# A change to a kernel

A Trainium2 kernel in raw Bass. Each change is traced through the code before it is run; then its result is given, and at the end why.

## The inputs

From the reference program:

~~~python
D_MODEL = 2048
BATCH = 1
SEQ = 256
DEPTH = 1
BRANCH_WIDTH = 1024
N_BRANCHES = 3
BLOCK_Q = 128
NORM_EPS = 1e-6
DA_HEADS = 8
DA_HEAD_DIM = 64
DA_V_DIM = 2 * DA_HEAD_DIM
ML_HEADS = 4
ML_QK_DIM = 128
ML_V_DIM = 256
ML_CONV = 4
ML_CHUNK = 64
ML_QK_WIDTH = 2 * ML_HEADS * ML_QK_DIM
DSA_HEADS = 8
DSA_LATENT = 256
DSA_V_DIM = 128
IDX_HEADS = 16
IDX_DIM = 64
IDX_TOPK_MAX = 256
IN_SPLITS = (
    DA_HEADS * 2 * DA_HEAD_DIM,
    DA_HEADS * 2 * DA_HEAD_DIM,
    DA_HEADS * DA_V_DIM,
    BRANCH_WIDTH,
    ML_QK_WIDTH,
    ML_HEADS * ML_V_DIM,
    2 * ML_HEADS,
    BRANCH_WIDTH,
    BRANCH_WIDTH,
    DSA_HEADS * DSA_LATENT,
    DSA_LATENT,
    IDX_HEADS * IDX_DIM,
    IDX_DIM,
    IDX_HEADS,
    BRANCH_WIDTH,
    N_BRANCHES * D_MODEL,
)
N_IN = sum(IN_SPLITS)
kernel_name = "hybrid_diffattn_mlstm_dsa_gated"
_drawn_inputs = setup_inputs
def setup_inputs(seed: int = 0) -> dict:
    key = jax.random.key(seed)
    ks = jax.random.split(key, 16)
    nrm = jax.random.normal
    f32 = jnp.float32
    x = nrm(ks[0], (BATCH, SEQ, D_MODEL), f32)
    pre_norm_g = 1.0 + 0.02 * nrm(ks[1], (DEPTH, D_MODEL), f32)
    w_in = nrm(ks[2], (DEPTH, D_MODEL, N_IN), f32) * (D_MODEL ** -0.5)
    da_lambda = 0.1 * nrm(ks[3], (DEPTH, 4, DA_HEAD_DIM), f32)
    da_norm_g = 1.0 + 0.02 * nrm(ks[4], (DEPTH, DA_V_DIM), f32)
    ml_conv_w = nrm(ks[5], (DEPTH, ML_CONV, ML_QK_WIDTH), f32) * (ML_CONV ** -0.5)
    ml_conv_b = 0.02 * nrm(ks[6], (DEPTH, ML_QK_WIDTH), f32)
    base = jnp.stack([jnp.zeros((ML_HEADS,), f32), jnp.linspace(3.0, 6.0, ML_HEADS, dtype=f32)])
    ml_gate_b = base[None] + 0.1 * nrm(ks[7], (DEPTH, 2, ML_HEADS), f32)
    ml_norm_g = 1.0 + 0.02 * nrm(ks[8], (DEPTH, ML_V_DIM), f32)
    dsa_kv_norm_g = 1.0 + 0.02 * nrm(ks[9], (DEPTH, DSA_LATENT), f32)
    dsa_ik_norm_g = 1.0 + 0.02 * nrm(ks[10], (DEPTH, IDX_DIM), f32)
    dsa_w_uv = nrm(ks[11], (DEPTH, DSA_HEADS, DSA_LATENT, DSA_V_DIM), f32) * (DSA_LATENT ** -0.5)
    w_branch = nrm(ks[12], (DEPTH, N_BRANCHES, BRANCH_WIDTH, D_MODEL), f32) * (BRANCH_WIDTH ** -0.5)
    w_out = nrm(ks[13], (DEPTH, D_MODEL, D_MODEL), f32) * (D_MODEL ** -0.5)
    post_norm_g = 1.0 + 0.02 * nrm(ks[14], (DEPTH, D_MODEL), f32)
    return {"x": x, "pre_norm_g": pre_norm_g, "w_in": w_in, "da_lambda": da_lambda,
            "da_norm_g": da_norm_g, "ml_conv_w": ml_conv_w, "ml_conv_b": ml_conv_b,
            "ml_gate_b": ml_gate_b, "ml_norm_g": ml_norm_g, "dsa_kv_norm_g": dsa_kv_norm_g,
            "dsa_ik_norm_g": dsa_ik_norm_g, "dsa_w_uv": dsa_w_uv, "w_branch": w_branch,
            "w_out": w_out, "post_norm_g": post_norm_g}
def setup_inputs(seed=0):
    import zlib
    import numpy as np
    out = dict(_drawn_inputs(seed))
    spreads = {}
    factors = {'da_lambda': 8.0,
     'da_norm_g': 4.81,
     'ml_conv_b': 8.0,
     'ml_norm_g': 7.666,
     'dsa_kv_norm_g': 8.0,
     'dsa_ik_norm_g': 3.815,
     'post_norm_g': 3.942}
    for name, (base, spread) in spreads.items():
        noise = np.random.default_rng([zlib.crc32(name.encode()), seed]).standard_normal(out[name].shape)
        drawn = base * np.exp(spread * noise) if base else spread * noise
        out[name] = __import__('jax').numpy.asarray(drawn.astype(out[name].dtype))
    for name, factor in factors.items():
        out[name] = (out[name] * factor).astype(out[name].dtype)
    return out
~~~

## The kernel

This version passes the check below. Parts that the changes do not touch are left out, as marked.

~~~python
import math
from contextlib import ExitStack
import concourse.bass as bass
from concourse import mybir
F32 = mybir.dt.float32
F32R = mybir.dt.float32r
ALU = mybir.AluOpType
ACT = mybir.ActivationFunctionType
AX = mybir.AxisListType
P = 128
D_MODEL = 2048
SEQ = 256
TILES = SEQ // P
KT = D_MODEL // P
WIDTH = 1024
YT = WIDTH // P
BRANCHES = 3
EPS = 1e-6
LAM_INIT = 0.8 - 0.6 * math.exp(0.0)
DA_HEADS, DA_DIM, DA_V = 8, 64, 128
ML_HEADS, ML_QK, ML_V, ML_CONV = 4, 128, 256, 4
DSA_HEADS, DSA_LATENT, DSA_V = 8, 256, 128
IDX_HEADS, IDX_DIM, TOPK = 16, 64, SEQ // 4
COL_A = 0
COL_ML_QKV = 4096
COL_ML_IF = 6144
COL_ML_OZ = 6152
COL_DSA_Q = 8200
COL_DSA_KV = 10248
COL_IQ = 10504
COL_IK = 11528
COL_DSA_Z = 11608
COL_GATES = 12632
KV0, IK0, IW0, IF0, SMALL = 0, 256, 320, 336, 344
X_LOADS = 8
X_COLS = D_MODEL // X_LOADS
GROUP = 512
UNIT_KT = 2
RING = 4
AHEAD = 4
FULL_UNITS = KT // UNIT_KT
HALF_UNITS = YT // UNIT_KT
IDX_TURNS = 2
IQ_TURN = 2
LATE = SEQ - TOPK
MASKED = -1e38
TAKEN = -3e38
class Part:
    def __init__(self, unit0, group0, turns, units, groups):
        self.unit0, self.group0, self.turns, self.units, self.groups = unit0, group0, turns, units, groups
    def unit(self, i, k):
        return i * self.units + (self.unit0 + k)
    def group(self, i, k):
        return i * self.groups + (self.group0 + k)
    def next(self, turns, units, groups):
        return Part(self.unit0 + self.turns * self.units, self.group0 + self.turns * self.groups,
                    turns, units, groups)
PA0 = Part(0, 0, 1, 2 * FULL_UNITS, 2)
PS = PA0.next(1, FULL_UNITS, 1)
PA1 = PS.next(1, 2 * FULL_UNITS, 2)
PA = PA1.next(2, 2 * FULL_UNITS, 2)
PB = PA.next(4, 2 * FULL_UNITS, 2)
PC = PB.next(4, 2 * FULL_UNITS, 2)
PAIR_UNITS = FULL_UNITS + HALF_UNITS
PP = [PC.next(4, PAIR_UNITS, 2)]
PV = PP[0].next(1, 2, 2)
PP.append(PV.next(4, PAIR_UNITS, 2))
PP.append(PP[1].next(4, PAIR_UNITS, 2))
PO = PP[2].next(1, 4 * FULL_UNITS, 4)
ALL_UNITS = PO.unit0 + PO.units
LAST_KEPT = RING
def landed_count(part, i, k):
    use = (part.unit0 + k) // RING
    small0, small1 = PS.unit0 // RING, PA1.unit0 // RING
    small_uses = min(max(use + 1 - small0, 0), small1 - small0)
    return i * (16 * part.units // RING) + (16 * (use + 1) + 32 * small_uses)
def unit_width(part, k):
    return SMALL if PS.unit0 <= part.unit0 + k < PA1.unit0 else GROUP
class Steps:
    def __init__(self, engine, sem):
        self.engine, self.sem, self.base, self.k, self.per, self.i = engine, sem, 0, 0, 0, 0
    def enter(self, i, per):
        self.base, self.i, self.per, self.k = self.base + self.k, i, per, 0
    def leave(self, turns):
        assert self.k == self.per, (self.k, self.per)
        self.base, self.k, self.per, self.i = self.base + turns * self.per, 0, 0, 0
    def step(self, instruction):
        self.k += 1
        instruction.then_inc(self.sem, 1)
        self.engine.wait_ge(self.sem, self.i * self.per + (self.base + self.k))
def build(nc, x, pre_norm_g, w_in, da_lambda, da_norm_g, ml_conv_w, ml_conv_b, ml_gate_b, ml_norm_g,
          dsa_kv_norm_g, dsa_ik_norm_g, dsa_w_uv, w_branch, w_out, post_norm_g, out):
    with ExitStack() as ctx:
        def sb(name, shape, dt=F32):
            return ctx.enter_context(nc.sbuf_tensor(name, shape, dt))
        def sem(name):
            return ctx.enter_context(nc.semaphore(name))
        xboth = sb("xboth", [P, KT, 2, SEQ], F32R)
        xhi, xlo = xboth[:, :, 0, :], xboth[:, :, 1, :]
        raw = sb("raw", [P, RING, UNIT_KT, GROUP])
        whi = sb("whi", [P, RING, UNIT_KT, GROUP], F32R)
        wlo = sb("wlo", [P, RING, UNIT_KT, GROUP], F32R)
# ... lines 103 to 111 left out
        ident = sb("ident", [P, P])
# ... lines 113 to 116 left out
        cols = sb("cols", [P, 56])
# ... lines 118 to 147 left out
        def view(base, at, *shape):
            n = 1
            for s in shape:
                n *= s
            flat = base[:, at:at + n]
            if len(shape) == 2:
                return flat.rearrange("p (a b) -> p a b", a=shape[0])
            if len(shape) == 3:
                return flat.rearrange("p (a b c) -> p a b c", a=shape[0], b=shape[1])
            return flat
# ... lines 158 to 188 left out
        rows_g = ya_blk[0:KT, 0, 0:P]
# ... lines 190 to 202 left out
        out_sb = area0[:, :, 0:D_MODEL]
        x_again = area0[:, :, D_MODEL:2 * D_MODEL]
        post_g = area1[:, 0, D_MODEL:2 * D_MODEL]
        stream = [[ctx.enter_context(nc.psum_tensor(f"stream{g}{t}", [P, GROUP], F32)) for t in range(TILES)]
                  for g in range(2)]
        M = [ctx.enter_context(nc.psum_tensor(f"mixer{n}", [P, GROUP], F32)) for n in range(4)]
        x_banks = [M[1], M[2], M[3], stream[1][0], stream[1][1], M[0], M[1], M[2]]
        def out_pair(g):
            return (PP[2].group0 + g) % 2
        iq_group0 = PC.group0 + 2 * IQ_TURN
        iq_banks = [stream[(iq_group0 + j // 2) % 2][j % 2] for j in range(4)]
        x_landed = [sem(f"x_landed{n}") for n in range(X_LOADS)]
        rows_landed, g_landed = sem("rows_landed"), sem("g_landed")
        consts_landed = sem("consts_landed")
        half_landed, half_whi, half_wlo = sem("half_landed"), sem("half_whi"), sem("half_wlo")
        raw_landed = [sem(f"raw_landed{n}") for n in range(RING)]
        uv_landed = sem("uv_landed")
        end_landed = sem("end_landed")
        stored = sem("stored")
        whi_ready = sem("whi_ready")
        wlo_ready = sem("wlo_ready")
# ... lines 224 to 229 left out
        rstdx_ready, x_turned = sem("rstdx_ready"), sem("x_turned")
        xhi_ready, xlo_ready = sem("xhi_ready"), sem("xlo_ready")
# ... lines 232 to 265 left out
        ROW_OUT = D_MODEL // GROUP
# ... lines 267 to 273 left out
        def _(sp):
            def load_group(units, part, i, k0, source, col, ahead=False, waited=False):
                for u in range(units):
                    k = k0 + u
                    slot = (part.unit0 + k) % RING
                    if not (waited and u == 0):
                        sp.wait_ge(wlo_ready, part.unit(i, k) - RING + 1 + (ahead and u == units - 1))
                    sp.dma_start(raw[:, slot, :, :],
                                 source[:, UNIT_KT * u:UNIT_KT * (u + 1), bass.ds(col, GROUP)]
                                 ).then_inc(raw_landed[slot], 16)
            def load_small(u):
                slot = (PS.unit0 + u) % RING
                sp.wait_ge(wlo_ready, PS.unit(0, u) - RING + 1)
                for at, col, n in ((KV0, COL_DSA_KV, DSA_LATENT), (IK0, COL_IK, IDX_DIM + IDX_HEADS),
                                   (IF0, COL_ML_IF, 2 * ML_HEADS)):
                    sp.dma_start(raw[:, slot, :, at:at + n],
                                 w_in_d[:, UNIT_KT * u:UNIT_KT * (u + 1), col:col + n]
                                 ).then_inc(raw_landed[slot], 16)
            def load_x(n):
                part_of_x = slice(n * X_COLS, (n + 1) * X_COLS)
                sp.dma_start(x_sb[:, :, part_of_x], x_d[:, :, part_of_x]).then_inc(x_landed[n], 16)
            def load_first(u):
                if u >= RING:
                    sp.wait_ge(wlo_ready, u - RING + 1)
                for j in range(UNIT_KT) if u == 0 else (slice(None),):
                    sp.dma_start(raw[:, u % RING, j, :],
                                 w_in_d[:, UNIT_KT * u:UNIT_KT * (u + 1), COL_A:COL_A + GROUP][:, j, :]
                                 ).then_inc(half_landed if u == 0 and j == 0 else raw_landed[u % RING], 16)
            sp.dma_start(rows_g[:, :], pre_norm_g[0].rearrange("(b d) -> b d", d=P)).then_inc(g_landed, 16)
            for u in range(FULL_UNITS):
                load_x(u)
                load_first(u)
            sp.dma_start(rows[0:32, :], ml_conv_w[0].rearrange("j (b d) -> (j b) d", d=P)).then_inc(rows_landed, 16)
            sp.dma_start(rows[32:40, :], ml_conv_b[0].rearrange("(b d) -> b d", d=P)).then_inc(rows_landed, 16)
            load_group(FULL_UNITS, PA0, 0, FULL_UNITS, w_in_d, COL_A + GROUP)
            for to, of in ((lam_in[:, :, :].rearrange("p a b -> p (a b)"), da_lambda[0].rearrange("a b -> (a b)")),
                           (da_g[:, :], da_norm_g[0]), (ml_g[:, :], ml_norm_g[0]), (kv_g[:, :], dsa_kv_norm_g[0]),
                           (ik_g[:, :], dsa_ik_norm_g[0]), (gate_b[:, :], ml_gate_b[0].rearrange("a b -> (a b)"))):
                sp.dma_start(to, of.partition_broadcast(P)).then_inc(consts_landed, 16)
            for u in range(FULL_UNITS):
                load_small(u)
# ... lines 315 to 330 left out
            for b in range(BRANCHES):
                if b == 1:
                    for g in range(2):
                        slot = (PV.unit0 + g) % RING
                        sp.wait_ge(wlo_ready, PV.unit0 + g - RING + 1)
                        for c in range(2):
                            if c == 1:
                                sp.wait_ge(uv_landed, 16 * (g + 1))
                            sp.dma_start(raw[:, slot, c, :].rearrange("p (h v) -> p h v", v=P),
                                         dsa_w_uv[0, 4 * g:4 * g + 4, c * P:(c + 1) * P].rearrange("h p v -> p h v")
                                         ).then_inc(raw_landed[slot] if c else uv_landed, 16)
                with sp.Fori(0, PP[b].turns) as i:
                    load_group(FULL_UNITS, PP[b], i, 0, w_in_d, i * GROUP + (COL_GATES + b * D_MODEL), ahead=True)
                    load_group(HALF_UNITS, PP[b], i, FULL_UNITS, w_branch_d[b], i * GROUP, waited=True)
            sp.wait_ge(y_psum, 8)
            for t in range(TILES):
                sp.dma_start(x_again[:, t, :], x_d[:, t, :]).then_inc(end_landed, 16)
            sp.dma_start(post_g, post_norm_g[0].partition_broadcast(P)).then_inc(end_landed, 16)
            for g in range(ROW_OUT):
                load_group(FULL_UNITS, PO, 0, g * FULL_UNITS, w_out_d, g * GROUP)
            for t in range(TILES):
                for g in range(ROW_OUT):
                    columns = slice(g * GROUP, (g + 1) * GROUP)
                    sp.wait_ge(y_dve, t * ROW_OUT + g + 1)
                    sp.dma_start(out_d[:, t, columns], out_sb[:, t, columns]).then_inc(stored, 16)
            sp.wait_ge(stored, 16 * TILES * ROW_OUT)
        @block.gpsimd
        def _(pool):
# ... lines 359 to 380 left out
            def fetch_da(at, n):
                nc.gpsimd.tensor_copy((da_q, da_k, da_v)[n], area0[:, :, bass.ds(at + n * WIDTH, P)]
                                      ).then_inc(da_v_fetched if n == 2 else da_fetched, 1)
            def put_da(at):
                nc.gpsimd.tensor_tensor(da_sq, da_o, da_o, ALU.mult).then_inc(da_pool, 1)
                nc.gpsimd.tensor_copy(area0[:, :, bass.ds(at, P)], da_o).then_inc(da_pool, 1)
# ... lines 387 to 424 left out
            def fetch_iw(at):
                nc.gpsimd.tensor_copy(iw_pair, small[:, :, bass.ds(at, 2)]).then_inc(iw_fetched, 1)
# ... lines 427 to 438 left out
        def _(act):
            def round_unit(part, i, k):
                n = k + AHEAD
                slot = (part.unit0 + n) % RING
                width = unit_width(part, n)
                act.wait_ge(raw_landed[slot], landed_count(part, i, n))
                if part.unit0 + n >= RING:
                    act.wait_ge(units_done, part.unit(i, n) - RING + 1)
                nc.scalar.activation(whi[:, slot, :, 0:width], raw[:, slot, :, 0:width], ACT.Copy
                                     ).then_inc(whi_ready, 1)
            def take_group(part, i, k_end, bank_pair, to, width=GROUP):
                act.wait_ge(units_done, part.unit(i, k_end))
                for t in range(TILES):
                    nc.scalar.activation(to[t], stream[bank_pair][t][:, 0:width], ACT.Copy, scale=rstdx[:, t:t + 1]
                                         ).then_inc(banks_free, 1)
            act.wait_ge(cols_turned, 1)
            nc.scalar.activation(cols[:, 40:56], M[0][:, 0:KT], ACT.Copy).then_inc(cols_ready, 1)
            act.wait_ge(cols_ready, 1)
            for b in range(8):
                act.wait_ge(x_turned, b + 1)
                for k in range(2 * b, 2 * b + 2):
                    nc.scalar.activation(xhi[:, k, :], x_banks[b][:, (k % 2) * SEQ:(k % 2 + 1) * SEQ], ACT.Copy,
                                         scale=cols[:, 40 + k:41 + k]).then_inc(xhi_ready, 1)
                if b == 0:
                    for j in range(UNIT_KT):
                        act.wait_ge(raw_landed[0] if j else half_landed, 16)
                        nc.scalar.activation(whi[:, 0, j, :], raw[:, 0, j, :], ACT.Copy
                                             ).then_inc(whi_ready if j else half_whi, 1)
                else:
                    round_unit(PA0, 0, b - AHEAD)
            def square_x(t):
                nc.scalar.activation(area1[:, t, 0:D_MODEL], x_sb[:, t, :], ACT.Square,
                                     accum_out=ssx[:, t:t + 1]).then_inc(ssx_ready, 1)
            def take_da(part, i, g, of_turn):
                take_group(part, i, (g + 1) * FULL_UNITS, (part.group0 + g) % 2,
                           [area0[:, t, bass.ds(i * 2 * GROUP + (of_turn * 2 + g) * GROUP, GROUP)]
                            for t in range(TILES)])
# ... lines 476 to 509 left out
            act.wait_ge(conv_turned, 1)
            nc.scalar.activation(cols[:, 0:40], M[3][:, 0:40], ACT.Copy).then_inc(cols_ready, 1)
            act.wait_ge(prep_turned, 1)
            nc.scalar.activation(cT, M[0][:, :].rearrange("p (c s) -> p c s", c=2), ACT.Copy).then_inc(prep_copied, 1)
            act.wait_ge(prep_turned, 2)
            nc.scalar.activation(ikT, M[1][:, 0:SEQ], ACT.Copy).then_inc(prep_copied, 1)
            act.wait_ge(row_ready, 2)
            nc.scalar.activation(row_c, row_c, ACT.Exp, scale=-1.0).then_inc(row_act, 1)
            with act.Fori(0, PB.turns) as i:
                for s in range(2):
                    h = i * 2 + s
                    for u in range(FULL_UNITS):
                        round_unit(PB, i, s * FULL_UNITS + u)
                        if u == 1:
# ... lines 524 to 526 left out
                            nc.scalar.activation(da_sig, area0[:, :, bass.ds(h * P + 3 * WIDTH, P)], ACT.Tanh,
                                                 scale=0.5).then_inc(da_tz, 1)
                        if u == 3:
                            act.wait_ge(da_negmax, h * 2 + 2)
# ... lines 531 to 536 left out
                        if u == 6:
                            act.wait_ge(da_aT_psum, h + 1)
                            nc.scalar.activation(da_aT, M[3][:, 0:3 * P], ACT.Copy).then_inc(da_aT_ready, 1)
                    take_group(PB, i, (s + 1) * FULL_UNITS, (PB.group0 + s) % 2,
                               [area1[:, t, bass.ds(i * 2 * GROUP + s * GROUP, GROUP)] for t in range(TILES)])
# ... lines 542 to 553 left out
            def mlstm_turn(i, take):
                for v in range(2 * FULL_UNITS):
                    round_unit(PC, i, v)
                    if v == 1:
                        act.wait_ge(ml_T_psum, i + 1)
                        nc.scalar.activation(ml_xT[:, :, ML_CONV - 1:], M[0][:, :].rearrange("p (a s) -> p a s", a=2),
                                             ACT.Copy).then_inc(ml_xT_ready, 1)
                    if v == 4:
                        act.wait_ge(ml_conv, i + 1)
                        nc.scalar.activation(ml_sT, ml_cT, ACT.Tanh, scale=0.5).then_inc(ml_ts, 1)
                        act.wait_ge(ml_arg, i * 2 + 2)
                        nc.scalar.activation(ml_E, ml_E, ACT.Exp).then_inc(ml_exp, 1)
                    if v == 11:
                        act.wait_ge(ml_gated, i + 1)
                        nc.scalar.activation(ml_to, area1[:, :, bass.ds(i * ML_V + 2 * WIDTH, ML_V)], ACT.Tanh,
                                             scale=0.5).then_inc(ml_toz, 1)
                        nc.scalar.activation(ml_tz, area1[:, :, bass.ds(i * ML_V + 3 * WIDTH, ML_V)], ACT.Tanh,
                                             scale=0.5).then_inc(ml_toz, 1)
                    if v == 3:
                        act.wait_ge(ya_psum, i + 1)
                        nc.scalar.activation(yhi[:, bass.ds(i * 2, 2), :],
                                             M[2][:, :].rearrange("p (k s) -> p k s", k=2), ACT.Copy
                                             ).then_inc(yhi_ready, 1)
                    if take and v in (FULL_UNITS - 1, 2 * FULL_UNITS - 1):
                        g = v // FULL_UNITS
                        take_group(PC, i, (g + 1) * FULL_UNITS, (PC.group0 + g) % 2,
                                   [area0[:, t, bass.ds(i * 2 * GROUP + g * GROUP, GROUP)] for t in range(TILES)])
# ... lines 581 to 586 left out
            def gates(part, i, n0):
                act.wait_ge(units_done, part.unit(i, FULL_UNITS))
                act.wait_ge(prod_ready, i * 2 + (2 * n0 + 2))
                for t in range(TILES):
                    nc.scalar.activation(sig[:, t, :], stream[part.group0 % 2][t][:, :], ACT.Tanh,
                                         scale=half_rstdx[:, t:t + 1]).then_inc(gate_tanh, 1)
# ... lines 593 to 612 left out
            def turn_y(n):
                for b in range(4):
                    act.wait_ge(y_psum, 4 * n + b + 1)
                    nc.scalar.activation(yhi[:, 2 * b:2 * b + 2, :], M[b][:, :].rearrange("p (k s) -> p k s", k=2),
                                         ACT.Copy).then_inc(yhi_ready, 1)
# ... lines 618 to 625 left out
            with act.Fori(0, PP[1].turns) as i:
                for v in range(PAIR_UNITS):
# ... lines 628 to 634 left out
                    if u == 2:
# ... lines 636 to 641 left out
                        nc.scalar.activation(dsa_sig, area0[:, :, bass.ds(h * P + 3 * WIDTH, P)], ACT.Tanh,
                                             scale=0.5).then_inc(dsa_tz, 1)
                    if u == 3:
                        act.wait_ge(dsa_pT_psum, h + 1)
                        nc.scalar.activation(dsa_pT, M[2][:, 0:3 * P], ACT.Copy).then_inc(dsa_pT_ready, 1)
                    if v == FULL_UNITS - 1:
                        gates(PP[1], i, 4)
            act.wait_ge(units_done, PP[2].unit0)
            turn_y(1)
            def merged_high(b):
                act.wait_ge(merged_psum, b + 1)
                nc.scalar.activation(xhi[:, 2 * b:2 * b + 2, :], M[b % 4][:, :].rearrange("p (k s) -> p k s", k=2),
                                     ACT.Copy).then_inc(merged_hi, 1)
            with act.Fori(0, PP[2].turns - 1) as i:
                for v in range(PAIR_UNITS):
# ... lines 657 to 688 left out
        def _(dve):
            steps = Steps(dve, dve_step)
            def split_unit(part, i, k):
                n = k + AHEAD
                slot = (part.unit0 + n) % RING
                width = unit_width(part, n)
                dve.wait_ge(whi_ready, part.unit(i, n) + 1)
                nc.vector.tensor_tensor(wlo[:, slot, :, 0:width], raw[:, slot, :, 0:width],
                                        whi[:, slot, :, 0:width].bitcast(F32), ALU.subtract).then_inc(wlo_ready, 1)
            nc.vector.memset(spare[0], 0.0).then_inc(banks_free, 4)
            nc.vector.memset(spare[1], 0.0).then_inc(da_o_out, 1)
            nc.vector.memset(spare[2], 0.0).then_inc(ml_h_ready, 2)
            nc.vector.memset(spare[3], 0.0).then_inc(ml_gated, 1)
            nc.vector.memset(spare[4], 0.0).then_inc(ylo_ready, 1)
            nc.vector.memset(spare[6], 0.0).then_inc(dsa_y, 1)
            nc.vector.memset(spare[7], 0.0).then_inc(gate_tanh, 2)
            nc.vector.memset(spare[8], 0.0).then_inc(prod_ready, 2)
            steps.step(nc.vector.memset(one, 1.0))
            dve.wait_ge(cols_ready, 1)
            for b in range(8):
                dve.wait_ge(xhi_ready, 2 * b + 2)
                for k in range(2 * b, 2 * b + 2):
                    nc.vector.scalar_tensor_tensor(xlo[:, k, :], x_banks[b][:, (k % 2) * SEQ:(k % 2 + 1) * SEQ],
                                                   cols[:, 40 + k:41 + k], xhi[:, k, :].bitcast(F32),
                                                   ALU.mult, ALU.subtract).then_inc(xlo_ready, 1)
                if b == 0:
                    for j in range(UNIT_KT):
                        dve.wait_ge(whi_ready if j else half_whi, 1)
                        nc.vector.tensor_tensor(wlo[:, 0, j, :], raw[:, 0, j, :], whi[:, 0, j, :].bitcast(F32),
                                                ALU.subtract).then_inc(wlo_ready if j else half_wlo, 1)
                else:
                    split_unit(PA0, 0, b - AHEAD)
            for u in range(FULL_UNITS - AHEAD, FULL_UNITS):
                split_unit(PA0, 0, u)
            dve.wait_ge(ssx_ready, 2)
            nc.vector.tensor_scalar(rstdx, ssx, 1.0 / D_MODEL, EPS, ALU.mult, ALU.add).then_inc(msx_ready, 1)
            dve.wait_ge(stdx_ready, 1)
            nc.vector.reciprocal(rstdx, rstdx).then_inc(rstdx_ready, 1)
            dve.wait_ge(rstdx_ready, 1)
            nc.vector.tensor_scalar(half_rstdx, rstdx, 0.5, None, ALU.mult).then_inc(rstdx_ready, 1)
            for u in range(FULL_UNITS, 2 * FULL_UNITS):
                split_unit(PA0, 0, u)
            for u in range(FULL_UNITS):
                split_unit(PS, 0, u)
            for v in range(2 * FULL_UNITS):
# ... lines 734 to 757 left out
                if v == 3:
# ... lines 759 to 767 left out
                    nc.vector.scalar_tensor_tensor(gate_in[:, :, ML_HEADS:], gate_in[:, :, ML_HEADS:], 0.0, forget_t,
                                                   ALU.min, ALU.subtract).then_inc(kv_normed, 1)
                if v == 4:
                    dve.wait_ge(kv_std_ready, 1)
# ... lines 772 to 844 left out
            dve.wait_ge(rows_copied, 4)
            def take_iq(g):
                for j in range(4):
                    if j < 3:
                        dve.wait_ge(iq_block, 3 * g + j + 1)
                    else:
                        dve.wait_ge(units_done, PC.unit(IQ_TURN, (g + 1) * FULL_UNITS))
                    nc.vector.tensor_reduce(iqT[g][:, j, TOPK:], iq_banks[j][:, 0:2 * LATE].rearrange("p (a s) -> p s a", a=2),
                                            AX.X, ALU.add).then_inc(iq_taken, 1)
                nc.vector.memset(spare[0], 0.0).then_inc(banks_free, TILES)
            def mlstm_turn(i, take):
                for v in range(2 * FULL_UNITS):
                    split_unit(PC, i, v)
                    if take and v % FULL_UNITS == FULL_UNITS - 3:
                        take_iq(v // FULL_UNITS)
                    if v == 2:
                        dve.wait_ge(ml_xT_ready, i + 1)
                        dve.wait_ge(ml_fetched, i * 6 + 6)
                        for j in range(ML_CONV):
                            for a in range(2):
                                x_j = ml_xT[:, a, j:j + SEQ]
# ... lines 866 to 883 left out
                                                yhi[:, bass.ds(i * 2, 2), :].bitcast(F32), ALU.subtract
                                                ).then_inc(ylo_ready, 1)
                    if v == 5:
                        dve.wait_ge(ml_ts, i + 1)
                        nc.vector.scalar_tensor_tensor(ml_cT, ml_sT, 1.0, ml_cT, ALU.add, ALU.mult
                                                       ).then_inc(ml_cT_ready, 1)
                    if v == 8:
                        dve.wait_ge(ml_scores, i + 1)
                        dve.wait_ge(ml_E_ready, i + 1)
                        nc.vector.scalar_tensor_tensor(ml_w, M[1][:, 0:3 * P], 0.25 * ML_QK ** -0.5, ml_E,
                                                       ALU.mult, ALU.mult
                                                       ).then_inc(ml_w_ready, 1)
                    if v == 11:
# ... lines 897 to 969 left out
            def carry_wait():
                nc.vector.tensor_copy(wait_carrier, causal[:, 0:1])
# ... lines 972 to 988 left out
            def turn_y(n):
                for b in range(4):
                    dve.wait_ge(yhi_ready, 4 + 4 * n + b + 1)
                    nc.vector.tensor_tensor(ylo[:, 2 * b:2 * b + 2, :], M[b][:, :].rearrange("p (k s) -> p k s", k=2),
                                            yhi[:, 2 * b:2 * b + 2, :].bitcast(F32), ALU.subtract
                                            ).then_inc(ylo_ready, 1)
# ... lines 995 to 1035 left out
            def merged_low(b):
                dve.wait_ge(merged_hi, b + 1)
                nc.vector.tensor_tensor(xlo[:, 2 * b:2 * b + 2, :], M[b % 4][:, :].rearrange("p (k s) -> p k s", k=2),
                                        xhi[:, 2 * b:2 * b + 2, :].bitcast(F32), ALU.subtract).then_inc(merged_lo, 1)
            for v in range(PAIR_UNITS):
                split_unit(PP[2], PP[2].turns - 1, v)
# ... lines 1042 to 1045 left out
            def take_out(g, t):
                columns = slice(g * GROUP, (g + 1) * GROUP)
                dve.wait_ge(out_ss, TILES * g + t + 1)
                nc.vector.tensor_tensor(out_sb[:, t, columns], stream[out_pair(g)][t][:, :], post_g[:, columns],
                                        ALU.mult).then_inc(out_taken, 1)
# ... lines 1051 to 1075 left out
                                                   x_again[:, t, g * GROUP:(g + 1) * GROUP],
                                                   ALU.mult, ALU.add).then_inc(y_dve, 1)
        @block.tensor
        def _(pe):
            def multiply(part, i, k, u, units, bank_pair, left_hi, left_lo, width=GROUP, tiles=range(TILES)):
                slot = (part.unit0 + k) % RING
                halves = part is PA0 and k == 0
                if not halves:
                    pe.wait_ge(wlo_ready, part.unit(i, k) + 1)
                for j in range(UNIT_KT):
                    if halves:
                        pe.wait_ge(wlo_ready if j else half_wlo, 1)
                    kt = UNIT_KT * u + j
                    first, final = kt == 0, kt == UNIT_KT * units - 1
                    for t in tiles:
                        to = stream[bank_pair][t][:, 0:width]
                        tokens = slice(t * P, (t + 1) * P)
                        high, low = whi[:, slot, j, 0:width], wlo[:, slot, j, 0:width]
                        nc.tensor.matmul(to, left_hi[:, kt, tokens], high, start=first, stop=False)
                        nc.tensor.matmul(to, left_hi[:, kt, tokens], low, start=False, stop=False)
                        last = nc.tensor.matmul(to, left_lo[:, kt, tokens], high, start=False, stop=final)
                if tiles[-1] == TILES - 1:
                    last.then_inc(units_done, 1)
                elif final:
                    last.then_inc(out_first_done, 1)
            def open_banks(part, i, k):
                pe.wait_ge(banks_free, i * (2 * part.groups) + (2 * (part.group0 + k) + 2))
            pe.wait_ge(masks_ready, 1)
            pe.wait_ge(g_landed, 16)
            nc.tensor.transpose(M[0][:, 0:KT], rows_g[:, :], ident[0:KT, 0:KT]).then_inc(cols_turned, 1)
            def turn_x(b):
                pe.wait_ge(x_landed[b], 16)
                if b == 5:
                    pe.wait_ge(cols_ready, 1)
                if b >= 6:
                    pe.wait_ge(xlo_ready, 2 * (b - 6) + 2)
                for j in range(2):
                    for t in range(TILES):
                        kt = 2 * b + j
                        last = nc.tensor.transpose(x_banks[b][:, j * SEQ + t * P:j * SEQ + (t + 1) * P],
                                                   x_sb[:, t, kt * P:(kt + 1) * P], ident[:, :])
                last.then_inc(x_turned, 1)
            def keep_busy(n):
                for _ in range(n):
                    nc.tensor.transpose(stream[0][1][:, 0:P], ident[:, :], ident[:, :])
            keep_busy(6)
            turn_x(0)
            keep_busy(8)
            for u in range(FULL_UNITS):
                if u == 1:
                    for b in range(1, 3):
                        turn_x(b)
                pe.wait_ge(xlo_ready, UNIT_KT * (u + 1))
                multiply(PA0, 0, u, u, FULL_UNITS, 0, xhi, xlo)
                if 0 < u < FULL_UNITS - 2:
                    turn_x(u + 2)
            open_banks(PA0, 0, 1)
            for u in range(FULL_UNITS):
                multiply(PA0, 0, FULL_UNITS + u, u, FULL_UNITS, 1, xhi, xlo)
            open_banks(PS, 0, 0)
            for u in range(FULL_UNITS):
# ... lines 1137 to 1146 left out
            pe.wait_ge(rows_landed, 2 * 16)
            nc.tensor.transpose(M[3][:, 0:40], rows[:, :], ident[0:40, 0:40]).then_inc(conv_turned, 1)
            pe.wait_ge(kv_normed, 7)
            for c in range(2):
# ... lines 1151 to 1236 left out
            def project_iq_pair(v):
                for blocks in ((0, 1), (2, 3)):
                    for n in (v, v + 1):
                        project_iq(n, blocks)
            def mlstm_turn(i):
                for v in range(2 * FULL_UNITS):
                    g, u = v // FULL_UNITS, v % FULL_UNITS
                    if i is IQ_TURN:
                        if u in (0, FULL_UNITS - 2):
                            project_iq_pair(v)
                        elif u not in (1, FULL_UNITS - 1):
                            project_iq(v, range(4))
                    else:
                        if u == 0:
                            if i is IQ_TURN + 1:
                                pe.wait_ge(iq_taken, 6 + 2 * g)
                            open_banks(PC, i, g)
                        multiply(PC, i, v, u, FULL_UNITS, (PC.group0 + g) % 2, xhi, xlo)
                    if v == 1:
                        pe.wait_ge(ml_fetched, i * 6 + 2)
                        for a in range(2):
                            for t in range(TILES):
                                last = nc.tensor.transpose(M[0][:, a * SEQ + t * P:a * SEQ + (t + 1) * P],
                                                           ml_qk[:, a, t, :], ident[:, :])
                        last.then_inc(ml_T_psum, 1)
                    if v == 3:
                        pe.wait_ge(ya_fetched, i + 1)
                        pe.wait_ge(rows_copied, 4)
                        pe.wait_ge(ml_h_ready, i * 2 + 2)
                        for j in range(2):
                            for t in range(TILES):
                                last = nc.tensor.transpose(M[2][:, j * SEQ + t * P:j * SEQ + (t + 1) * P],
                                                           ya_blk[:, t, j * P:(j + 1) * P], ident[:, :])
                        last.then_inc(ya_psum, 1)
                    if v == 7:
                        pe.wait_ge(ml_cT_ready, i + 1)
                        nc.tensor.matmul(M[1][:, 0:SEQ], ml_cT[:, 1, 0:P], ml_cT[:, 0, :], start=True, stop=True)
                        nc.tensor.matmul(M[1][:, SEQ:3 * P], ml_cT[:, 1, P:], ml_cT[:, 0, P:], start=True, stop=True
                                         ).then_inc(ml_scores, 1)
                    if v == 10:
                        pe.wait_ge(ml_w_ready, i + 1)
                        pe.wait_ge(ml_fetched, i * 6 + 3)
                        pe.wait_ge(ylo_ready, i + 2)
                        n = ML_V + 1
                        nc.tensor.matmul(M[2][:, 0:n], ml_w[:, 0:P], ml_v[:, 0, :], start=True, stop=True)
                        nc.tensor.matmul(M[3][:, 0:n], ml_w[:, P:2 * P], ml_v[:, 0, :], start=True, stop=False)
                        nc.tensor.matmul(M[3][:, 0:n], ml_w[:, 2 * P:], ml_v[:, 1, :], start=False, stop=True
                                         ).then_inc(ml_num, 1)
# ... lines 1285 to 1288 left out
            def gate_units(part, i, v, n0):
                if v == 0:
                    pe.wait_ge(gate_tanh, i * 2 + (2 * n0 + 2))
                multiply(part, i, v, v, FULL_UNITS, part.group0 % 2, xhi, xlo)
            def branch_units(part, i, v, n0, ylo_count):
                if v == FULL_UNITS:
                    pe.wait_ge(prod_ready, i * 2 + (2 * n0 + 2))
                    pe.wait_ge(banks_free, 4 + 2 * PP[0].group0)
                    pe.wait_ge(ylo_ready, ylo_count)
                multiply(part, i, v, v - FULL_UNITS, HALF_UNITS, (part.group0 + 1) % 2, yhi, ylo)
            def turn_y(area):
                for b in range(4):
                    for j in range(2):
                        for t in range(TILES):
                            kt = 2 * b + j
                            last = nc.tensor.transpose(M[b][:, j * SEQ + t * P:j * SEQ + (t + 1) * P],
                                                       area[:, t, 3 * WIDTH + kt * P:3 * WIDTH + (kt + 1) * P],
                                                       ident[:, :])
                    last.then_inc(y_psum, 1)
# ... lines 1308 to 1382 left out
            def turn_merged(b):
                for j in range(2):
                    for t in range(TILES):
                        kt = 2 * b + j
                        last = nc.tensor.transpose(M[b % 4][:, j * SEQ + t * P:j * SEQ + (t + 1) * P],
                                                   mixed[:, t, kt * P:(kt + 1) * P], ident[:, :])
                last.then_inc(merged_psum, 1)
# ... lines 1390 to 1426 left out
_INS = ["x", "pre_norm_g", "w_in", "da_lambda", "da_norm_g", "ml_conv_w", "ml_conv_b", "ml_gate_b", "ml_norm_g",
        "dsa_kv_norm_g", "dsa_ik_norm_g", "dsa_w_uv", "w_branch", "w_out", "post_norm_g"]
def kernel(**inputs):
# ... lines 1430 to 1434 left out
    for name in _INS:
        a = np.ascontiguousarray(inputs[name])
        arrays[f"in_{name}"] = a
        args.append(nc.dram_tensor(f"in_{name}", a.shape, mybir.dt.from_np(a.dtype), kind="ExternalInput").ap())
    out = nc.dram_tensor("out_0", (1, SEQ, D_MODEL), F32, kind="ExternalOutput").ap()
# ... lines 1440 to 1443 left out
~~~

## The check

Each version is built for the chip and then run in the instruction-level simulator with its race detector on. The run must end, and the outputs must be finite and agree with the reference within bounds. A version can fail by a data race, a semaphore race, a deadlock, NaN or inf, wrong values, a read of memory that it has not written, or a refusal by the build. The simulator fills memory that was never written with NaN and refuses most reads of bytes that still belong to an earlier tile.

## Change 1, to the kernel above

~~~diff
--- before.py
+++ after.py
@@ -206,7 +206,9 @@
         stream = [[ctx.enter_context(nc.psum_tensor(f"stream{g}{t}", [P, GROUP], F32)) for t in range(TILES)]
                   for g in range(2)]
         M = [ctx.enter_context(nc.psum_tensor(f"mixer{n}", [P, GROUP], F32)) for n in range(4)]
-        x_banks = [M[1], M[2], M[3], stream[1][0], stream[1][1], M[0], M[1], M[2]]
+        x_banks = [M[1], M[2], stream[1][0], stream[1][1], M[0], M[1], M[2], M[3]]
+        def x_bank(k):
+            return M[3] if k == 1 else x_banks[k // 2]
         def out_pair(g):
             return (PP[2].group0 + g) % 2
         iq_group0 = PC.group0 + 2 * IQ_TURN
@@ -214,7 +216,8 @@
         x_landed = [sem(f"x_landed{n}") for n in range(X_LOADS)]
         rows_landed, g_landed = sem("rows_landed"), sem("g_landed")
         consts_landed = sem("consts_landed")
-        half_landed, half_whi, half_wlo = sem("half_landed"), sem("half_whi"), sem("half_wlo")
+        half_landed = [sem(f"half_landed{n}") for n in range(2)]
+        half_whi, half_wlo = sem("half_whi"), sem("half_wlo")
         raw_landed = [sem(f"raw_landed{n}") for n in range(RING)]
         uv_landed = sem("uv_landed")
         end_landed = sem("end_landed")
@@ -292,17 +295,27 @@
             def load_x(n):
                 part_of_x = slice(n * X_COLS, (n + 1) * X_COLS)
                 sp.dma_start(x_sb[:, :, part_of_x], x_d[:, :, part_of_x]).then_inc(x_landed[n], 16)
-            def load_first(u):
+            def load_first(u, halves=(slice(None),)):
                 if u >= RING:
                     sp.wait_ge(wlo_ready, u - RING + 1)
-                for j in range(UNIT_KT) if u == 0 else (slice(None),):
+                for j in halves:
                     sp.dma_start(raw[:, u % RING, j, :],
                                  w_in_d[:, UNIT_KT * u:UNIT_KT * (u + 1), COL_A:COL_A + GROUP][:, j, :]
-                                 ).then_inc(half_landed if u == 0 and j == 0 else raw_landed[u % RING], 16)
-            sp.dma_start(rows_g[:, :], pre_norm_g[0].rearrange("(b d) -> b d", d=P)).then_inc(g_landed, 16)
-            for u in range(FULL_UNITS):
+                                 ).then_inc(half_landed[u] if j == 0 else raw_landed[u % RING], 16)
+            load_x(0)
+            load_first(0, (0,))
+            load_x(1)
+            load_first(0, (1,))
+            load_first(1, (0, 1))
+            for u in range(2, 4):
                 load_x(u)
                 load_first(u)
+            for n in range(4, 6):
+                load_x(n)
+            for u in range(4, FULL_UNITS):
+                load_first(u)
+                if u < 6:
+                    load_x(u + 2)
             sp.dma_start(rows[0:32, :], ml_conv_w[0].rearrange("j (b d) -> (j b) d", d=P)).then_inc(rows_landed, 16)
             sp.dma_start(rows[32:40, :], ml_conv_b[0].rearrange("(b d) -> b d", d=P)).then_inc(rows_landed, 16)
             load_group(FULL_UNITS, PA0, 0, FULL_UNITS, w_in_d, COL_A + GROUP)
@@ -451,20 +464,31 @@
                 for t in range(TILES):
                     nc.scalar.activation(to[t], stream[bank_pair][t][:, 0:width], ACT.Copy, scale=rstdx[:, t:t + 1]
                                          ).then_inc(banks_free, 1)
+            nc.scalar.dma_start(rows_g[:, :], pre_norm_g[0].rearrange("(b d) -> b d", d=P)).then_inc(g_landed, 16)
             act.wait_ge(cols_turned, 1)
             nc.scalar.activation(cols[:, 40:56], M[0][:, 0:KT], ACT.Copy).then_inc(cols_ready, 1)
             act.wait_ge(cols_ready, 1)
-            for b in range(8):
-                act.wait_ge(x_turned, b + 1)
+            def x_high(k):
+                nc.scalar.activation(xhi[:, k, :], x_bank(k)[:, (k % 2) * SEQ:(k % 2 + 1) * SEQ], ACT.Copy,
+                                     scale=cols[:, 40 + k:41 + k]).then_inc(xhi_ready, 1)
+            def round_half(u, j):
+                act.wait_ge(raw_landed[u] if j else half_landed[u], 16)
+                nc.scalar.activation(whi[:, u, j, :], raw[:, u, j, :], ACT.Copy
+                                     ).then_inc(whi_ready if j else half_whi, 1)
+            for j in range(2):
+                act.wait_ge(x_turned, j + 1)
+                x_high(j)
+                round_half(0, j)
+            for b in range(1, 8):
+                if b >= 4:
+                    round_unit(PA0, 0, b - AHEAD)
+                act.wait_ge(x_turned, b + 2)
                 for k in range(2 * b, 2 * b + 2):
-                    nc.scalar.activation(xhi[:, k, :], x_banks[b][:, (k % 2) * SEQ:(k % 2 + 1) * SEQ], ACT.Copy,
-                                         scale=cols[:, 40 + k:41 + k]).then_inc(xhi_ready, 1)
-                if b == 0:
-                    for j in range(UNIT_KT):
-                        act.wait_ge(raw_landed[0] if j else half_landed, 16)
-                        nc.scalar.activation(whi[:, 0, j, :], raw[:, 0, j, :], ACT.Copy
-                                             ).then_inc(whi_ready if j else half_whi, 1)
-                else:
+                    x_high(k)
+                if b == 1:
+                    for j in range(2):
+                        round_half(1, j)
+                elif b < 4:
                     round_unit(PA0, 0, b - AHEAD)
             def square_x(t):
                 nc.scalar.activation(area1[:, t, 0:D_MODEL], x_sb[:, t, :], ACT.Square,
@@ -705,18 +729,28 @@
             nc.vector.memset(spare[8], 0.0).then_inc(prod_ready, 2)
             steps.step(nc.vector.memset(one, 1.0))
             dve.wait_ge(cols_ready, 1)
-            for b in range(8):
+            def x_low(k):
+                dve.wait_ge(xhi_ready, k + 1)
+                nc.vector.scalar_tensor_tensor(xlo[:, k, :], x_bank(k)[:, (k % 2) * SEQ:(k % 2 + 1) * SEQ],
+                                               cols[:, 40 + k:41 + k], xhi[:, k, :].bitcast(F32),
+                                               ALU.mult, ALU.subtract).then_inc(xlo_ready, 1)
+            def split_half(u, j):
+                dve.wait_ge(whi_ready if j else half_whi, u + 1)
+                nc.vector.tensor_tensor(wlo[:, u, j, :], raw[:, u, j, :], whi[:, u, j, :].bitcast(F32),
+                                        ALU.subtract).then_inc(wlo_ready if j else half_wlo, 1)
+            for j in range(2):
+                x_low(j)
+                split_half(0, j)
+            for b in range(1, 8):
+                if b >= 4:
+                    split_unit(PA0, 0, b - AHEAD)
                 dve.wait_ge(xhi_ready, 2 * b + 2)
                 for k in range(2 * b, 2 * b + 2):
-                    nc.vector.scalar_tensor_tensor(xlo[:, k, :], x_banks[b][:, (k % 2) * SEQ:(k % 2 + 1) * SEQ],
-                                                   cols[:, 40 + k:41 + k], xhi[:, k, :].bitcast(F32),
-                                                   ALU.mult, ALU.subtract).then_inc(xlo_ready, 1)
-                if b == 0:
-                    for j in range(UNIT_KT):
-                        dve.wait_ge(whi_ready if j else half_whi, 1)
-                        nc.vector.tensor_tensor(wlo[:, 0, j, :], raw[:, 0, j, :], whi[:, 0, j, :].bitcast(F32),
-                                                ALU.subtract).then_inc(wlo_ready if j else half_wlo, 1)
-                else:
+                    x_low(k)
+                if b == 1:
+                    for j in range(2):
+                        split_half(1, j)
+                elif b < 4:
                     split_unit(PA0, 0, b - AHEAD)
             for u in range(FULL_UNITS - AHEAD, FULL_UNITS):
                 split_unit(PA0, 0, u)
@@ -855,8 +889,8 @@
             def mlstm_turn(i, take):
                 for v in range(2 * FULL_UNITS):
                     split_unit(PC, i, v)
-                    if take and v % FULL_UNITS == FULL_UNITS - 3:
-                        take_iq(v // FULL_UNITS)
+                    if take and v == 2 * FULL_UNITS - 3:
+                        take_iq(1)
                     if v == 2:
                         dve.wait_ge(ml_xT_ready, i + 1)
                         dve.wait_ge(ml_fetched, i * 6 + 6)
@@ -887,6 +921,8 @@
                         dve.wait_ge(ml_ts, i + 1)
                         nc.vector.scalar_tensor_tensor(ml_cT, ml_sT, 1.0, ml_cT, ALU.add, ALU.mult
                                                        ).then_inc(ml_cT_ready, 1)
+                        if take:
+                            take_iq(0)
                     if v == 8:
                         dve.wait_ge(ml_scores, i + 1)
                         dve.wait_ge(ml_E_ready, i + 1)
@@ -1079,12 +1115,13 @@
         def _(pe):
             def multiply(part, i, k, u, units, bank_pair, left_hi, left_lo, width=GROUP, tiles=range(TILES)):
                 slot = (part.unit0 + k) % RING
-                halves = part is PA0 and k == 0
+                halves = part is PA0 and k < 2
                 if not halves:
                     pe.wait_ge(wlo_ready, part.unit(i, k) + 1)
                 for j in range(UNIT_KT):
                     if halves:
-                        pe.wait_ge(wlo_ready if j else half_wlo, 1)
+                        pe.wait_ge(xlo_ready, UNIT_KT * k + j + 1)
+                        pe.wait_ge(wlo_ready if j else half_wlo, k + 1)
                     kt = UNIT_KT * u + j
                     first, final = kt == 0, kt == UNIT_KT * units - 1
                     for t in tiles:
@@ -1101,33 +1138,33 @@
             def open_banks(part, i, k):
                 pe.wait_ge(banks_free, i * (2 * part.groups) + (2 * (part.group0 + k) + 2))
             pe.wait_ge(masks_ready, 1)
+            def keep_busy(n):
+                for _ in range(n):
+                    nc.tensor.transpose(stream[0][1][:, 0:P], ident[:, :], ident[:, :])
+            keep_busy(4)
             pe.wait_ge(g_landed, 16)
             nc.tensor.transpose(M[0][:, 0:KT], rows_g[:, :], ident[0:KT, 0:KT]).then_inc(cols_turned, 1)
+            keep_busy(5)
             def turn_x(b):
                 pe.wait_ge(x_landed[b], 16)
-                if b == 5:
+                if b == 4:
                     pe.wait_ge(cols_ready, 1)
-                if b >= 6:
-                    pe.wait_ge(xlo_ready, 2 * (b - 6) + 2)
+                if b >= 5:
+                    pe.wait_ge(xlo_ready, 2 * (b - 5) + 2)
                 for j in range(2):
                     for t in range(TILES):
                         kt = 2 * b + j
-                        last = nc.tensor.transpose(x_banks[b][:, j * SEQ + t * P:j * SEQ + (t + 1) * P],
+                        last = nc.tensor.transpose(x_bank(kt)[:, j * SEQ + t * P:j * SEQ + (t + 1) * P],
                                                    x_sb[:, t, kt * P:(kt + 1) * P], ident[:, :])
-                last.then_inc(x_turned, 1)
-            def keep_busy(n):
-                for _ in range(n):
-                    nc.tensor.transpose(stream[0][1][:, 0:P], ident[:, :], ident[:, :])
+                    if b == 0 or j == 1:
+                        last.then_inc(x_turned, 1)
+            turn_x(0)
             keep_busy(6)
-            turn_x(0)
-            keep_busy(8)
+            turn_x(1)
             for u in range(FULL_UNITS):
-                if u == 1:
-                    for b in range(1, 3):
-                        turn_x(b)
-                pe.wait_ge(xlo_ready, UNIT_KT * (u + 1))
+                pe.wait_ge(xlo_ready, UNIT_KT * u + (1 if u == 0 else 2))
                 multiply(PA0, 0, u, u, FULL_UNITS, 0, xhi, xlo)
-                if 0 < u < FULL_UNITS - 2:
+                if u + 2 < FULL_UNITS:
                     turn_x(u + 2)
             open_banks(PA0, 0, 1)
             for u in range(FULL_UNITS):
~~~

### Trace

1. Hunks in order.
- `x_banks` is permuted, and `x_bank(k)` sends k=1 to M[3].
- `half_landed` becomes two semaphores.
- SP: unit 1 is loaded in halves, the x loads are reordered, and the `rows_g` load leaves SP.
- ACT: it issues the `rows_g` DMA; new `x_high`, `round_half`; for b>=4 `round_unit` moves ahead of the x work.
- DVE: `x_low`, `split_half`, the same reorder.
- DVE `mlstm_turn`: `take_iq(0)` moves after the `ml_cT` product at v=5; `take_iq(1)` stays at v=13.
- PE `multiply`: halves for k<2, with an `xlo_ready` wait per half.
- PE start: `keep_busy` placement, `turn_x` thresholds, nine `x_turned` increments, loop order.

2. Banks. k=0 uses M[1] columns 0:256. k=1 uses M[3] columns 256:512. Then b=1 M[2], b=2 stream[1][0], b=3 stream[1][1], b=4 M[0], b=5 M[1], b=6 M[2], b=7 M[3].
PE writes through `x_bank(kt)` with `j * SEQ`; ACT and DVE read through `x_bank(k)` with `(k % 2) * SEQ`. For k=1 all three name M[3][:, 256:512].
Reuse: M[0] at b=4 waits `cols_ready` 1, after ACT's copy of it. `2 * (b - 5) + 2` gives 2 at b=5 (k=0,1 consumed, M[1] free), 4 at b=6 (k=2,3, M[2] free) and 6 at b=7, past the 2 that M[3] needs. `x_low` itself waits for `xhi_ready`, so ACT's reads are covered too.

3. Could two engines meet in one bank? The Trainium skill's page on PSUM says that different engines on one bank and quadrant collide, reads included.
At b=0 ACT reads M[1] after `x_turned` 1 while PE may write M[3]: different banks. DVE's `x_low(0)` reads M[1] after `xhi_ready` 1 while ACT may read M[3]: different again. `x_low(1)` waits for 2, after ACT has left M[3].
For b>=1 ACT and DVE share a bank across two k; there `dve.wait_ge(xhi_ready, 2 * b + 2)` holds DVE until both ACT reads finish.
Stream[1] is rewritten by group 1 only after PE waited `xlo_ready` 16 at u=7. The later `M[3][:, 0:40]` transpose follows that wait as well, so M[3] being last at b=7 is safe.

4. `x_turned`. `if b == 0 or j == 1` increments twice for b=0 and once for b=1..7, total 9. ACT waits 1 and 2, then `b + 2`: 3 at b=1, 6 at b=4, 9 at b=7. Each equals the exact count after `turn_x(b)`. The incrementing engine is PE alone, whose matmuls complete in program order by the skill's TensorE page.

5. Loads. SP order: x0, unit 0 half 0, x1, unit 0 half 1, unit 1 halves, x2, unit 2, x3, unit 3, x4, x5, unit 4, x6, unit 5, x7, unit 6, unit 7. All eight x slices and units are present once.
`half_landed[u] if j == 0` is met only for j=0, u in {0,1}; `slice(None) == 0` is false, so whole units go to `raw_landed[u % RING]`.
raw_landed[1] gets 16 from unit 1's second half, then 16 from unit 5. `landed_count(PA0, 0, 5)` is 32, which agrees. Unit 1's first half has its own semaphore, and `round_half(1, 0)` waits on it, so a late first half is not hidden by the second.

6. Half counts. ACT: `half_whi` 1, `whi_ready` 1, `half_whi` 2, `whi_ready` 2; then round_unit n=2,3 make 3,4. DVE waits `u + 1` on the matching semaphore: 1,1,2,2. It raises `half_wlo` 1, `wlo_ready` 1, `half_wlo` 2, `wlo_ready` 2. PE waits `half_wlo` k+1 for j=0 and `wlo_ready` k+1 for j=1. PE's `xlo_ready` is 1,2 for k=0 and 3,4 for k=1, matching kt.
Is slot 1 overwritten early? Unit 5's load waits `wlo_ready` 2, raised by `split_half(1, 1)`. Its sibling `split_half(1, 0)` came before on DVE, whose queue the skill calls strict FIFO, and a next instruction not held starts only as the earlier pipe empties; ACT's reads precede DVE's waits. Also `half_wlo` 1's relation in slot 0 has the same form. The input bytes of half 0 are read before half 1's instruction completes, so the slot is free.
Unit 5's rounding into whi slot 1 waits `units_done` 2, after PE's unit 1; wlo slot 1 follows through `whi_ready`.

7. Deadlock in the opening? ACT at b=4 first runs `round_unit` n=4: raw_landed[0] 32 (SP needs `wlo_ready` 1) and `units_done` 1. PE gives unit 0 from `half_wlo` 1, `wlo_ready` 1 and `xlo_ready` 2, all of b=0. ACT then wants `x_turned` 6, issued after PE's unit 2, which needs `xlo_ready` 6 and `wlo_ready` 3, both from b<=2.
At b=5: `units_done` 2 and `x_turned` 7 after unit 3, which needs `xlo_ready` 8 and `wlo_ready` 4, from b=3. At b=7: `units_done` 4, and `turn_x(7)` after unit 5, which needs `xlo_ready` 12 and `wlo_ready` 6, from b=5. Units 6 and 7 need b=6 and b=7.
x6 waits behind `wlo_ready` 1 and x7 behind 2 on SP; neither depends on x6 or x7. DVE follows ACT's order exactly, `split_unit` before the x work for b>=4. No cycle. `range(4, 8)` afterwards starts at n=8, continuing from 7.

8. The `rows_g` DMA on ACT: HWDGE may be issued from ACT, by the skill's DMA page. It is ACT's first printed instruction and waits on nothing. PE waits `g_landed` 16 before the transpose, and only that DMA raises `g_landed` in the printed lines. `ident` is read by the earlier `keep_busy(4)`, but `masks_ready` is already waited. `keep_busy` writes only stream[0][1], which unit 0 restarts with `start=first`; nothing reads it before.

9. `take_iq`. At IQ_TURN, v=5, DVE now waits `ml_ts` i+1 before `iq_block`. ACT raises `ml_ts` at v=4 after `ml_conv`; its `round_unit` there waits `units_done` base+5, which PE needs split units 0..4 for, already made by DVE by v=0.
PE's `ml_cT_ready` wait is at v=7, after unit 6's pair projection, so group 0's units do not sit behind it. A second group that needs `iq_taken` comes at v=8, after both. project_iq's body and parts of mlstm_turn are left out, so its exact waits are not judged. Printed order: `ml_cT` needs nothing from `take_iq(0)`, so serving it first closes no cycle.
Counts remain 4 per call, `iq_taken` 8 in all; `6 + 2 * g` at the next turn still follows `take_iq(1)`'s part. `v == 2 * FULL_UNITS - 3` is 13, as before. iqT and the ml_cT buffers show no new link.

10. Weighing. Every printed count, bank and slot closes. The riskiest new access is PE's rewriting of M[3] at b=7 after its early use for k=1; `pe.wait_ge(xlo_ready, 2 * (b - 5) + 2)` closes it. Left-out readers of `x_turned` are the remaining doubt. The forecast is a pass.

Verdict before the run: it passes the check (chance of passing: 90 in 100).

### Result

The version passed the check. It also gave the right result on a Trainium2 chip.

## Why change 1 passed

A near version failed with a semaphore race:

~~~text
SemaphoreRace: Activation (I-1397) waits for semaphore $111 half_landed >= 16, which can be met by SP (I-53) (incremented it to 16) and also by SP (I-56) (incremented it to 32): on hardware the wait may pass after either.
~~~

From that version to this one:

~~~diff
--- before.py
+++ after.py
@@ -217,5 +217,6 @@
         rows_landed, g_landed = sem("rows_landed"), sem("g_landed")
         consts_landed = sem("consts_landed")
-        half_landed, half_whi, half_wlo = sem("half_landed"), sem("half_whi"), sem("half_wlo")
+        half_landed = [sem(f"half_landed{n}") for n in range(2)]
+        half_whi, half_wlo = sem("half_whi"), sem("half_wlo")
         raw_landed = [sem(f"raw_landed{n}") for n in range(RING)]
         uv_landed = sem("uv_landed")
@@ -301,5 +302,5 @@
                     sp.dma_start(raw[:, u % RING, j, :],
                                  w_in_d[:, UNIT_KT * u:UNIT_KT * (u + 1), COL_A:COL_A + GROUP][:, j, :]
-                                 ).then_inc(half_landed if j == 0 else raw_landed[u % RING], 16)
+                                 ).then_inc(half_landed[u] if j == 0 else raw_landed[u % RING], 16)
             load_x(0)
             load_first(0, (0,))
@@ -472,5 +473,5 @@
                                      scale=cols[:, 40 + k:41 + k]).then_inc(xhi_ready, 1)
             def round_half(u, j):
-                act.wait_ge(raw_landed[u] if j else half_landed, 16 if j else 16 * (u + 1))
+                act.wait_ge(raw_landed[u] if j else half_landed[u], 16)
                 nc.scalar.activation(whi[:, u, j, :], raw[:, u, j, :], ACT.Copy
                                      ).then_inc(whi_ready if j else half_whi, 1)
~~~

The easiest place to break was the first halves of units 0 and 1. The change loads both units in halves, so SP now starts two `j == 0` DMAs with no wait between them: `load_first(0, (0,))`, then `load_first(1, (0, 1))`, since `sp.wait_ge` stands only under `u >= RING`.

In the near version both raised one `half_landed`, and ACT waited for `16 if j else 16 * (u + 1)`. The message says that the wait for 16 can be met by SP (I-53), which brought it to 16, and by SP (I-56), which brought it to 32: the first halves of units 0 and 1, the only two DMAs that raise it.

The Trainium skill's DMA page states the rule: a DMA's increment of 16 is made of separate engine completions, so with two DMAs in flight on one semaphore a wait can pass before the first has fully landed. It asks for one semaphore per in-flight slot.

The line that holds is `half_landed[u] if j == 0 else raw_landed[u % RING]`, met by `act.wait_ge(raw_landed[u] if j else half_landed[u], 16)`. Each `half_landed` gets one DMA. `raw_landed[1]` gets a second, from unit 5, but only after SP waits for `wlo_ready` 2, which follows ACT's wait for the first.

The trace in hindsight. The forecast was right. Step 5 decided it: it gave unit 1's first half "its own semaphore", the very point of the near version's message, and counted `raw_landed[1]` to 32. It did not say that a shared semaphore would race; step 6's `wlo_ready` 2 supplies the order before unit 5's load.

Step 2's banks recount from `x_banks`. Step 6 is false where it says that "a next instruction not held starts only as the earlier pipe empties": on the VectorE page it is a held instruction that waits for the earlier ones to finish, and one that is not held starts earlier. The passing run shows that slot 1 was still not overwritten early.

Step 9 rested in part on the left-out body of project_iq; the passing run settles that doubt for the simulator, and the correct chip result shows one good run.

To carry over. When a change splits a second DMA load into pieces, check that no wait on a semaphore counts only some of the DMAs in flight that raise it, and that a reused one is raised again only after the earlier wait has been met or after the increments that this wait counted.
